# A change to a kernel

A Trainium2 kernel in raw Bass. Each change is traced through the code before it is run; then its result is given, and at the end why.

## The inputs

From the reference program:

~~~python
D_MODEL = 1024
BATCH = 1
SEQ = 256
DEPTH = 2
N_A_LAYERS = DEPTH // 2
N_B_LAYERS = DEPTH - N_A_LAYERS
D_SSM = D_MODEL
SSM_GROUP = 16
N_GROUPS = D_SSM // SSM_GROUP
STATE = 64
N_HEADS = 16
HEAD_DIM = 64
D_ATT = N_HEADS * HEAD_DIM
D_FF = 2816
CONV_W = 3
Q_BLOCK = 128
EPS = 1e-6
DT_MIN = 1e-3
DT_MAX = 1e-1
N_HEADS_A = 16
N_KV_A = 4
HEAD_DIM_A = 64
WINDOW = 128
N_HEADS_B = 8
KEY_DIM_B = 128
VAL_DIM_B = 128
CONV_K = 4
CHUNK = 64
NUM_BUCKETS = 32
MAX_DISTANCE = 128
DN_ALPHA = (2 * DEPTH) ** 0.25
DN_BETA = (8 * DEPTH) ** -0.25
LN_EPS = 1e-5
NORM_EPS = 1e-6
NEG_INF = -1e30
Q_A = N_HEADS_A * HEAD_DIM_A
KV_W = N_KV_A * HEAD_DIM_A
QK_B = N_HEADS_B * KEY_DIM_B
V_B = N_HEADS_B * VAL_DIM_B
CONV_CH = 2 * QK_B + V_B
SPLIT_SIZES = (Q_A, KV_W, KV_W, CONV_CH, N_HEADS_B, N_HEADS_B, V_B, 2 * D_MODEL)
N_IN = sum(SPLIT_SIZES)
SPLIT_POINTS = tuple(int(s) for s in np.cumsum(SPLIT_SIZES)[:-1])
_drawn_inputs = setup_inputs
def setup_inputs(seed=0):
    out = dict(first_inputs(seed))
    for name, value in second_inputs(seed + 1).items():
        if name != "x":
            out[name + "_2"] = value
    return out
def setup_inputs(seed=0):
    import zlib
    import numpy as np
    out = dict(_drawn_inputs(seed))
    spreads = {}
    factors = {'norm_mix': 5.139,
     'norm_ffn': 2.668,
     'norm_kv': 5.112,
     'norm_final': 2.723,
     'ssm_a_re': 8.0,
     'ssm_b_re': 3.231,
     'ssm_b_im': 3.204,
     'ssm_c_re': 3.255,
     'ssm_c_im': 3.207,
     'ffn_conv_b': 7.917,
     'dn_norm_g_2': 6.942,
     'sinks_2': 8.0,
     'rel_bias_2': 3.131}
    for name, (base, spread) in spreads.items():
        noise = np.random.default_rng([zlib.crc32(name.encode()), seed]).standard_normal(out[name].shape)
        drawn = base * np.exp(spread * noise) if base else spread * noise
        out[name] = __import__('jax').numpy.asarray(drawn.astype(out[name].dtype))
    for name, factor in factors.items():
        out[name] = (out[name] * factor).astype(out[name].dtype)
    return out
~~~

## The kernel

This version passes the check below. Parts that the changes do not touch are left out, as marked.

~~~python
import math
from contextlib import ExitStack
import numpy as np
import concourse.bass as bass
from concourse import mybir
F32 = mybir.dt.float32
F32R = mybir.dt.float32r
ALU = mybir.AluOpType
ACT = mybir.ActivationFunctionType
AX_X = mybir.AxisListType.X
P = 128
SEQ = 256
D = 1024
KT = D // P
# ... lines 15 to 17 left out
DEPTH = 2
# ... lines 19 to 23 left out
GROUPS, GH, ST = 64, 16, 64
PAIRS = GROUPS // 2
Q = 4
NC_ = SEQ // Q
A1, A4_, F0, A8_, A16, A32, POWERS = 0, 3, 4, 8, 9, 10, 11
RING = 4
HEADS, HD = 16, 64
# ... lines 31 to 33 left out
LEVELS = 7
N_IN = 7696
BUCKETS = 32
PK, PN = 4, 512
RAW, SPL = 2, 3
TRP = 4
# ... lines 40 to 46 left out
SIDE = CONV_COLS + 3
C_ID, C_LE, C_LT, C_GT, C_ONE = (i * P for i in range(5))
C_LVL = 5 * P
C_PAIR = C_LVL + LEVELS * P
C_NEGU = C_PAIR + 8
C_NEGL = C_NEGU + P
C_EPS = C_NEGL + P
C_SAME = C_EPS + 1
# ... lines 55 to 79 left out
def plan():
    panels, gemms = [], {}
    def add(name, w, index, ktiles, columns):
        cols = []
# ... lines 84 to 123 left out
def build(nc, T, out):
# ... lines 125 to 127 left out
    with es:
        def sb(name, shape, dt=F32, stack=es):
            return stack.enter_context(nc.sbuf_tensor(name, shape, dt))
        sems = {}
        def sem(name):
            if name not in sems:
                sems[name] = es.enter_context(nc.semaphore(name))
            return sems[name]
# ... lines 136 to 141 left out
        xn = sb("xn", [P, TT, D])
        cst = sb("cst", [P, N_CONST])
        cols = sb("cols", [P, 6, 104])
        bdw_hi = sb("bdw_hi", [P, DEPTH, KT, 16], F32R)
        bdw_lo = sb("bdw_lo", [P, DEPTH, KT, 16], F32R)
# ... lines 147 to 150 left out
        snk = sb("snk", [P, DEPTH, HEADS])
        dng = sb("dng", [P, DEPTH, DK])
        def const(at, n=P):
            return cst[:, at:at + n]
        ident = const(C_ID)
        gb = sb("gb", [P, 2, D])
        tb = sb("tb", [P, 2, SEQ])
        s1 = ExitStack()
        uT = sb("uT", [P, KT, SEQ], F32, s1)
        Bm = sb("Bm", [P, 4, 2, PAIRS, 32], F32, s1)
        bu = sb("bu", [P, 2, PAIRS, NC_], F32, s1)
# ... lines 162 to 170 stand in the diff
        s1c.close()
        s1a = ExitStack()
        BT = sb("BT", [P, RING, 4, 2, P], F32, s1a)
        s1a.close()
        s1b = ExitStack()
        CAm = sb("CAm", [P, RING, Q, 2, 4, 32], F32, s1b)
        s1b.close()
        s1.close()
# ... lines 179 to 194 stand in the diff
        hbuf = sb("hbuf", [P, 2, 2, SEQ], F32, s2)
        s2.close()
        s3 = ExitStack()
        kT = sb("kT", [P, KT, SEQ], F32, s3)
        qT = sb("qT", [P, KT, SEQ], F32, s3)
        vn_ = sb("vnat", [P, TT, D], F32, s3)
        SW = 3 * P
        zS = sb("zS", [P, HEADS, SW], F32, s3)
        spS = sb("spS", [P, HEADS, SW], F32, s3)
# ... lines 204 to 233 left out
        acc = [es.enter_context(nc.psum_tensor(f"acc{i}", [P, 1024], F32)) for i in range(2)]
        trp = [es.enter_context(nc.psum_tensor(f"trp{i}", [P, 512], F32)) for i in range(TRP)]
        ftab_d = nc.dram_tensor("ftab_d", (HEADS, P, P), F32, kind="Internal").ap()
        raw_loaded = [sem(f"raw_loaded{i}") for i in range(RAW)]
        hi_ready, lo_ready, panel_used = sem("hi_ready"), sem("lo_ready"), sem("panel_used")
        acc_ready = sem("acc_ready")
        acc_freed = [sem("acc_freed0"), sem("acc_freed1")]
        use, filled = {}, {}
        n_use = n_fill = 0
        def uses(name, count, gemm=None):
            nonlocal n_use, n_fill
            use[name] = n_use
            for j in range(count):
                if gemm:
                    filled[n_use] = (panel_used, gemms[gemm][j][-1] + 1)
                else:
                    n_fill += 1
                    filled[n_use] = (acc_ready, n_fill)
                n_use += 1
        def gemm_uses(name):
            uses(name, len(gemms[name]), name)
# ... lines 255 to 265 stand in the diff
                n_use += 2
            if f + RING < 8:
                uses(f"BT{f + RING}", 1)
        use["y"] = n_use
        n_use += 2
        gemm_uses("glu")
        gemm_uses("up0"), gemm_uses("down0")
        gemm_uses("kv")
        for half in range(2):
            gemm_uses(f"q{half}"), uses(f"z{half}", 4)
        uses("rem", 8), uses("oT", 2)
# ... lines 277 to 305 left out
        def y_tiles(f, n=1):
            return A4(use["y"] + f // 4)[:, f % 4:f % 4 + n]
        def wait_filled(eng, u):
            eng.wait_ge(*filled[u])
        def freed(u):
            return acc_freed[u % 2], 1
# ... lines 312 to 327 left out
        def gain_of(name):
            c0, c1 = cols[:, 0, :], cols[:, 1, :]
            if name.startswith("ln"):
                j, i = int(name[2]), int(name[4])
                at = (i * 3 + j) * 8
                return c0[:, 48 + at:48 + at + 8], c1[:, at:at + 8]
            at = {"mix0": 0, "mix1": 8, "ffn0": 16, "ffn1": 24, "kv": 32, "final": 96}[name]
# ... lines 335 to 345 left out
        def bc(ap, axis, n):
            a = ap.unsqueeze(axis)
            shape = list(a.shape)
            shape[axis] = n
            return a.to_broadcast(shape)
        class Steps:
# ... lines 352 to 356 left out
            def settle(self, but=0):
                self.eng.wait_ge(self.sem, self.n - but)
        def wait_evacuated(eng, u):
            eng.wait_ge(acc_freed[u % 2], u // 2 + 1)
        def rows_of(name):
            src = T[name]
            letters = " ".join("abcd"[:len(src.shape)])
            return src.rearrange(f"{letters} -> ({letters})").rearrange("(r c) -> r c", c=P)
        def parts_of_bu(f, k):
            if f % 2 == 0:
                return trp[k][:, 0:2 * NC_]
            return acc[(use[f"bu{f}"] + k // 2) % 2][:, k % 2 * 512:k % 2 * 512 + 2 * NC_]
        block = es.enter_context(nc.Block())
        @block.sync
        def _(sp):
            sp.dma_start(pn[:, 0, :], T["ssm_a_re"][0].rearrange("(k a) p -> k (a p)", a=2)).then_inc(sem("ssm_a_in"), 16)
# ... lines 373 to 384 stand in the diff
                sp.dma_start(row[:, :, 0, :], T["a_log_2"].partition_broadcast(P)).then_inc(sem("misc_in"), 16)
                sp.dma_start(row[:, :, 1, :], T["dt_bias_2"].partition_broadcast(P)).then_inc(sem("misc_in"), 16)
                sp.dma_start(snk[:, :, :], T["sinks_2"].partition_broadcast(P)).then_inc(sem("misc_in"), 16)
                sp.dma_start(dng[:, :, :], T["dn_norm_g_2"].partition_broadcast(P)).then_inc(sem("misc_in"), 16)
            for p, (w, index, k0, kt, (c0, c1)) in enumerate(panels):
                if p >= n_panels:
                    break
                src = T[w]
# ... lines 393 to 401 stand in the diff
                if p == SPL + 4:
                    sp.wait_ge(sem("CAm_ready"), 16)
                if p == SPL + 6:
                    sp.wait_ge(sem("E_ready"), 4)
                    sp.dma_start(cst[:, P:C_PAIR], T["const_masks"][:, P:C_PAIR]).then_inc(sem("masks_in"), 16)
                slot, half = raw[:, p % RAW, 0:kt, :], PN // 2
                if c1 == c0 + half:
                    sp.dma_start(slot, src[:, :, c0:c0 + PN]).then_inc(raw_loaded[p % RAW], 32)
                else:
                    sp.dma_start(slot[:, :, 0:half], src[:, :, c0:c0 + half]).then_inc(raw_loaded[p % RAW], 16)
                    sp.dma_start(slot[:, :, half:PN], src[:, :, c1:c1 + half]).then_inc(raw_loaded[p % RAW], 16)
            for t in range(TT):
                sp.wait_ge(sem("out_ready"), t + 1)
                sp.dma_start(out[0, t * P:t * P + P, :], x[:, t, :]).then_inc(sem("out_stored"), 16)
            sp.wait_ge(sem("out_stored"), 16 * TT)
        @block.gpsimd
        def _(pool):
# ... lines 419 to 421 left out
            def do(ins):
                step(ins)
                step.settle()
            for i, ((name, n, first),) in enumerate(COLUMN_TILES[2:], 2):
                pool.dma_start(stage[0:n, i, :], rows_of(name)[first:first + n, :]).then_inc(sem("conv_cols_in"), 16)
            nc.gpsimd.memset(Bm[0:ST, :, :, :, GH:32].rearrange("p l r k h -> p (l r k) h"), 0.0).then_inc(sem("Bm_cleared"), 1)
# ... lines 428 to 433 left out
            def load_gain(name):
                if name == "final":
                    pool.dma_start(gb[:, 0, :], T["norm_final"].partition_broadcast(P)).then_inc(sem("gain_in"), 32)
                else:
                    j, i = int(name[2]), int(name[4])
                    pool.dma_start(gb[:, 0, :], T["ln_g_2"][i, j].partition_broadcast(P)).then_inc(sem("gain_in"), 16)
                    pool.dma_start(gb[:, 1, :], T["ln_b_2"][i, j].partition_broadcast(P)).then_inc(sem("gain_in"), 16)
            def less_bias(name):
                bias = gain_of(name)[1]
                for g in range(4):
# ... lines 444 to 447 left out
                    ks = slice(2 * g, 2 * g + 2)
                    tt(hbuf[:, n % 2], xT_hi[:, ks, :].bitcast(F32), bc(bias[:, ks], 2, SEQ), ALU.subtract).then_inc(sem("less_bias"), 1)
            def natural(name):
# ... lines 451 to 460 left out
                pool.sem_inc(sem("xnat_ready"), 1)
# ... lines 462 to 466 left out
            for i in range(DEPTH):
# ... lines 468 to 473 left out
                tt(biasL[:, :, :], biasL[:, :, :], bc(const(C_NEGU), 1, HEADS), ALU.add).then_inc(sem("bias_ready"), 1)
                pool.wait_ge(sem("alo_ready"), 2 * (i + 1))
                for t in range(TT):
                    nc.gpsimd.tensor_copy(Ti[:, t], bc(ident, 1, DH)).then_inc(sem("Ti_init"), 1)
                for t in range(TT):
                    pool.wait_ge(sem("decay_exp"), 2 * (TT * i + t + 1))
                    tt(AT[:, t], AT[:, t], bc(const(C_LE), 1, DH), ALU.mult).then_inc(sem("decay_ready"), 1)
                    do(tt(L[:, t], L[:, t], bc(const(C_GT), 1, DH), ALU.mult))
                    tt(L[:, t], L[:, t], bc(sm[:, 0, t, :], 2, P), ALU.mult).then_inc(sem("decay_ready"), 1)
# ... lines 483 to 505 left out
        def _(act):
# ... lines 507 to 509 left out
            for i, parts in enumerate(COLUMN_TILES[:2]):
                at = 0
                for name, n in parts:
                    act.dma_start(stage[at:at + n, i, :], rows_of(name)[:n, :]).then_inc(sem("cols_in"), 16)
                    at += n
            act.dma_start(relb[:, :], T["rel_bias_2"]).then_inc(sem("buckets_in"), 16)
            act.dma_start(bsel[:, :], T["const_buckets"]).then_inc(sem("buckets_in"), 16)
            def split_hi(p):
                if p >= n_panels:
                    return
                act.wait_ge(raw_loaded[p % RAW], 32 * (p // RAW + 1))
                if p >= SPL:
                    act.wait_ge(panel_used, p - SPL + 1)
                kt = panels[p][3]
                A(w_hi[:, p % SPL, 0:kt, :], raw[:, p % RAW, 0:kt, :], ACT.Copy).then_inc(hi_ready, 1)
            def gemm(name, evacuate, after=None, columns=None):
                for j, ps in enumerate(gemms[name][:columns]):
                    for p in ps[:-1]:
                        split_hi(p + SPL)
                    evacuate(j, use[name] + j)
                    split_hi(ps[-1] + SPL)
                    if after:
                        after(j, use[name] + j)
# ... lines 533 to 535 left out
            def tsplit(name, gain=None, bias=None):
                for g in range(4):
# ... lines 538 to 540 left out
                    if gain is None:
                        A(xT_hi[:, 2 * g:2 * g + 2, :], tr, ACT.Copy).then_inc(sem("xhi_ready"), 2)
# ... lines 543 to 550 left out
            def ffn(f):
# ... lines 552 to 567 left out
                def hidden(j, u):
                    wait_evacuated(act, u)
                    A(hT_hi[:, 2 * j:2 * j + 2, :], hbuf[:, (f * 11 + j) % 2], ACT.Copy).then_inc(sem("hhi_ready"), 1)
# ... lines 571 to 575 left out
            A(par[:, 2, :], acc[u % 2][:, 2 * PAIRS:3 * PAIRS], ACT.Exp).then_inc(*freed(u))
            step.settle()
            act.sem_inc(sem("par_ready"), 1)
# ... lines 579 to 582 left out
            for i, parts in enumerate(COLUMN_TILES):
                n = sum(q[1] for q in parts)
                ins = A(cols[:, i, 0:n], acc[u % 2][:, i * P:i * P + n], ACT.Copy)
                if i < 5:
                    step(ins)
            step.settle()
            ins.then_inc(*freed(u))
            wait_evacuated(act, u)
            act.wait_ge(sem("angle_ready"), 1)
            A(par[:, 11, :], par[:, 4, :], ACT.Sin).then_inc(sem("trig_ready"), 1)
            A(par[:, 6, :], par[:, 4, :], ACT.Sin, scale=0.5).then_inc(sem("trig_ready"), 1)
            split_hi(0)
# ... lines 595 to 608 stand in the diff
                v = acc[u % 2][:, :].rearrange("p (f k a h) -> p f k a h", f=8, k=4, a=2)
                for a in range(2):
                    rows = slice(a * ST, a * ST + ST)
                    step(A(CT[rows, r].rearrange("p (f k) h -> p f k h", f=8), v[rows, :, :, a, :], ACT.Copy, scale=-1.0 if r else 1.0))
                step.settle()
                act.sem_inc(*freed(u))
            act.sem_inc(sem("CT_ready"), 1)
            u = use["ftab"]
            wait_filled(act, u)
# ... lines 618 to 625 stand in the diff
                if f >= RING:
                    act.wait_ge(sem("bu_filled"), 4 * (f - RING + 1))
                A(BT[:, f % RING].rearrange("p l r m -> p (l r m)"), acc[u % 2][:, :], ACT.Copy).then_inc(*freed(u))
            def driven(f):
                act.wait_ge(sem("bu_filled"), 4 * (f + 1))
                if f % 2 == 0:
                    for k in range(4):
                        A(bu[:, :, 4 * f + k, :], parts_of_bu(f, k).rearrange("p (r c) -> p r c", r=2), ACT.Copy).then_inc(sem("bu_copied"), 1)
                    return
                for h in range(2):
# ... lines 636 to 654 stand in the diff
                for a in range(2):
                    rows = slice(a * ST, a * ST + ST)
                    A(CAm[rows, f % RING, :, :, :, a * GH:a * GH + GH].rearrange("p j r k h -> p (j r) k h"),
                      CA[rows, :, :, 4 * f:4 * f + 4, :].rearrange("p j r k h -> p (j r) k h"), ACT.Copy).then_inc(sem("CAm_ready"), 1)
            for f in range(RING):
                step(A(CAm[:, f].rearrange("p j r k c -> p (j r) (k c)"), bc(ident, 1, 2 * Q), ACT.Copy, scale=0.0))
            step.settle()
            act.wait_ge(sem("CA_ready"), 1)
            for f in range(RING):
                cam(f)
            act.wait_ge(sem("ftab_stored"), 16)
            for q in range(4):
# ... lines 667 to 673 left out
                if q % 2:
                    ins.then_inc(*freed(use["y"] + q // 2))
# ... lines 676 to 679 left out
                A(xT_hi[:, 2 * q:2 * q + 2, :], tb[:, :, :], ACT.Copy).then_inc(sem("yhi_ready"), 1)
# ... lines 681 to 691 left out
            def kv(j, u):
# ... lines 693 to 697 left out
                ins.then_inc(*freed(u))
            gemm("kv", kv)
            tsplit("mix1", *gain_of("mix1"))
            for half in range(2):
                def queries(j, u):
                    wait_filled(act, u)
                    A(qT[:, 4 * half:4 * half + 4, :], A4(u), ACT.Copy, scale=HD ** -0.5).then_inc(*freed(u))
# ... lines 705 to 719 left out
            for j in range(2):
                u = use["oT"] + j
                wait_filled(act, u)
                A(xT_hi[:, 4 * j:4 * j + 4, :], A4(u), ACT.Copy).then_inc(sem("ohi_ready"), 1)
# ... lines 724 to 729 left out
            for i in range(DEPTH):
# ... lines 731 to 776 left out
                def gate_columns(j):
                    for t in range(TT):
                        if j < SIDE + 2:
                            to = sz[:, t, (j - SIDE) * PN:(j - SIDE + 1) * PN]
                        else:
                            g, c = divmod(j - SIDE - 2, 2)
                            to = gates[:, t, g, c * PN:(c + 1) * PN]
# ... lines 784 to 873 left out
        def _(dve):
            step = Steps(dve, "dve_steps")
            V_ = nc.vector
            def do(ins):
                step(ins)
                step.settle()
            def split_lo(p):
                if p >= n_panels:
                    return
                dve.wait_ge(hi_ready, p + 1)
                kt = panels[p][3]
                V_.tensor_tensor(w_lo[:, p % SPL, 0:kt, :], raw[:, p % RAW, 0:kt, :], w_hi[:, p % SPL, 0:kt, :].bitcast(F32),
                                 ALU.subtract).then_inc(lo_ready, 1)
            late = []
            def gemm(name, evacuate, after=None, hold=0, columns=None):
                last = gemms[name][:columns][-1][-1]
                for j, ps in enumerate(gemms[name][:columns]):
                    for p in ps[:-1]:
                        if p <= last - hold:
                            split_lo(p + SPL)
                    evacuate(j, use[name] + j)
                    if ps[-1] <= last - hold:
                        split_lo(ps[-1] + SPL)
                    if after:
                        after(j, use[name] + j)
                late.extend(range(last - hold + 1 + SPL, last + 1 + SPL))
# ... lines 900 to 936 left out
            def tsplit(name, gain=None, bias=None):
                for g in range(4):
# ... lines 939 to 941 left out
                    ks = slice(2 * g, 2 * g + 2)
# ... lines 943 to 953 left out
            def add_to_x(name, scale=None, nat=None):
# ... lines 955 to 959 left out
                def evacuate(j, u):
# ... lines 961 to 972 left out
                    add(u, j, slice(1, TT)).then_inc(*freed(u))
# ... lines 974 to 976 left out
            def ffn(f, scale=None, nat=None):
                def gate(j, u):
# ... lines 979 to 988 left out
                    V_.tensor_tensor(h, h, A4(u)[:, 2:4], ALU.mult).then_inc(*freed(u))
                def hidden(j, u):
# ... lines 991 to 993 left out
                    V_.tensor_tensor(hT_lo[:, ts_, :], hbuf[:, hn % 2], hT_hi[:, ts_, :].bitcast(F32), ALU.subtract).then_inc(sem("hlo_ready"), 1)
# ... lines 995 to 999 left out
            V_.memset(Bm[ST:P, :, :, :, 0:GH].rearrange("p l r k h -> p (l r k) h"), 0.0).then_inc(sem("Bm_cleared"), 1)
# ... lines 1001 to 1003 left out
            dve.sem_inc(sem("mag_in"), 1)
# ... lines 1005 to 1009 left out
            dve.sem_inc(sem("angle_ready"), 1)
# ... lines 1011 to 1018 left out
            for t in range(TT):
                ts(xn[:, t, :], x[:, t, :], nrm[:, 3, t:t + 1], None, ALU.mult).then_inc(sem("xn_ready"), 1)
# ... lines 1021 to 1023 left out
            def powers(to, of, n, by):
                t1, t2 = (tmpv[:, i, 0:n * 2 * PAIRS].rearrange("p (n r k) -> p n r k", n=n, r=2) for i in range(2))
# ... lines 1026 to 1036 left out
            negated(A1, A1 + 1)
            step(tt(pr(4), pr(3), pr(0), ALU.mult))
            step(tt(pr(7), im, pr(1), ALU.mult))
            step(tt(pr(8), im, pr(0), ALU.mult))
            do(tt(pr(2), pr(3), pr(1), ALU.mult))
            step(tt(pr(4), pr(4), pr(7), ALU.add))
            do(tt(pr(8), pr(8), pr(2), ALU.subtract))
            step(tt(W[:, F0, 0, :], pr(4), pr(9), ALU.mult))
            do(tt(W[:, F0, 2, :], pr(8), pr(9), ALU.mult))
            negated(F0, F0 + 1)
# ... lines 1047 to 1055 stand in the diff
                step(tt(wide[0], b_n[:, :, :, :], bc(bc(W[:, F0 + lag, 0, :], 1, 2), 3, GH), ALU.mult))
                do(tt(wide[1], b_n[:, ::-1], bc(W[:, F0 + lag, 1:3, :], 3, GH), ALU.mult))
                for a in range(2):
# ... lines 1059 to 1121 stand in the diff
                ks = slice(2 * q, 2 * q + 2)
                V_.tensor_tensor(xT_lo[:, ks, :], tb[:, :, :], xT_hi[:, ks, :].bitcast(F32), ALU.subtract).then_inc(sem("ylo_ready"), 1)
            def glu(j, u):
                dve.wait_ge(sem("glu_gate"), j + 1)
                h = hbuf[:, j % 2]
                V_.tensor_tensor(h, h, A2(u)[:, :, 0:PN // 2], ALU.mult).then_inc(*freed(u))
                wait_evacuated(dve, u)
                xs = x[:, :, j * PN // 2:(j + 1) * PN // 2]
                V_.tensor_tensor(xs, xs, h, ALU.add).then_inc(sem("glu_added"), 1)
# ... lines 1131 to 1145 left out
            for i in range(4):
                half = i // 2
                if i % 2 == 0:
                    gemm(f"q{half}", lambda j, u: None)
                    for n in range(4):
# ... lines 1151 to 1154 left out
                        V_.tensor_copy(zS[:, hs, :], v).then_inc(*freed(u))
# ... lines 1156 to 1161 left out
                V_.tensor_tensor(diagonal(spS, hs), diagonal(spS, hs), bc(bc(const(C_LT), 1, 2), 1, 4), ALU.mult).then_inc(sem("sp_ready"), 1)
            for i in range(8):
# ... lines 1164 to 1167 left out
                V_.tensor_tensor(zS[:, hs, :], zS[:, hs, :], v, ALU.subtract).then_inc(*freed(u))
                wait_evacuated(dve, u)
                V_.tensor_copy(mv[:, 0, 0:1], zS[:, 2 * i, 0:1]).then_inc(sem("logw_ready"), 1)
            for i in range(8):
                hs = slice(2 * i, 2 * i + 2)
                dve.wait_ge(sem("wexp_ready"), i + 1)
                V_.tensor_tensor(diagonal(zS, hs), diagonal(zS, hs), bc(bc(const(C_LT), 1, 2), 1, 2), ALU.mult).then_inc(sem("w_ready"), 1)
            for j in range(2):
                u = use["oT"] + j
                dve.wait_ge(sem("ohi_ready"), j + 1)
                V_.tensor_tensor(xT_lo[:, 4 * j:4 * j + 4, :], A4(u), xT_hi[:, 4 * j:4 * j + 4, :].bitcast(F32), ALU.subtract).then_inc(*freed(u))
# ... lines 1179 to 1395 left out
        def _(pe):
            mm = nc.tensor.matmul
            def claim(u):
                if u >= 2:
                    pe.wait_ge(acc_freed[u % 2], u // 2)
                return acc[u % 2]
# ... lines 1402 to 1406 left out
            def features(name, j, u, src, n0=0, n1=4, ready=None):
                out = A4(u)
                claim(u)
                for i, p in enumerate(gemms[name][j]):
                    pe.wait_ge(lo_ready, p + 1)
                    _, _, k0, kt, _ = panels[p]
                    if ready and j == 0:
                        ready(k0, kt)
                    for n in range(n0, n1):
                        for k in range(kt):
                            c = slice(n * P, n * P + P)
                            w = (w_hi[:, p % SPL, k, c], w_lo[:, p % SPL, k, c])
                            a = (src[0][:, k0 + k, :], src[1][:, k0 + k, :])
                            ins = product(out[:, n], (w, a), i == 0 and k == 0 and n % 2 == 0, i == len(gemms[name][j]) - 1 and k == kt - 1)
                    if n1 == 4:
                        ins.then_inc(panel_used, 1)
                    else:
                        values(name, j, u, src, p, i)
# ... lines 1425 to 1453 left out
            xT, hT = (xT_hi, xT_lo), (hT_hi, hT_lo)
            def xT_ready(name):
                return lambda k0, kt: pe.wait_ge(sem("xlo_ready"), 8 * tsplits[name] + k0 + kt)
            def stay_warm(bank, n):
                for _ in range(n):
                    mm(bank[:, 0:512], ident, cst[:, 0:512], start=True, stop=True, skip_group_check=True)
            def turn(name, src, ready, value):
# ... lines 1461 to 1463 left out
                for g in range(4):
                    n = 4 * tsplits[name] + g
                    if n >= TRP:
                        pe.wait_ge(sem("xlo_ready"), 2 * (n - TRP + 1))
# ... lines 1468 to 1484 left out
            for q in range(2):
                nc.tensor.transpose(a[:, q * PAIRS:(q + 1) * PAIRS], pn[:, q, :], cst[0:PAIRS, C_ID:C_ID + PAIRS])
            for h in range(2):
                ins = mm(a[h * ST:h * ST + ST, 2 * PAIRS:3 * PAIRS], pn[:, 2, h:h + 1].to_broadcast([PAIRS, ST]), cst[0:PAIRS, C_ID:C_ID + PAIRS],
                         start=True, stop=True, skip_group_check=True)
            ins.then_inc(acc_ready, 1)
            pe.wait_ge(sem("cols_in"), 16 * sum(len(t) for t in COLUMN_TILES[:2]))
            pe.wait_ge(sem("conv_cols_in"), 16 * len(COLUMN_TILES[2:]))
            a = claim(use["cols"])
            for i, parts in enumerate(COLUMN_TILES):
                n = sum(q[1] for q in parts)
                ins = nc.tensor.transpose(a[:, i * P:i * P + n], stage[0:n, i, :], cst[0:n, C_ID:C_ID + n])
# ... lines 1497 to 1502 stand in the diff
                for f in range(8):
                    ins = nc.tensor.transpose(a[:, f * P:f * P + P], c_n[:, r, f].rearrange("p a b -> p (a b)"), ident)
                ins.then_inc(acc_ready, 1)
# ... lines 1506 to 1514 stand in the diff
                        ins = nc.tensor.transpose(a[:, at:at + P], Bm[:, lag, r, 4 * f:4 * f + 4, :].rearrange("p k c -> p (k c)"), ident)
                ins.then_inc(acc_ready, 1)
            def driven(f):
                if f % 2:
                    claim(use[f"bu{f}"])
# ... lines 1520 to 1580 stand in the diff
                tokens("glu", j, use["glu"] + j, xT, lambda k0, kt: pe.wait_ge(sem("ylo_ready"), (k0 + kt) // 2))
            pe.wait_ge(sem("masks_in"), 32)
            turn_norm("ffn0")
            ffn(0, "ffn0")
            turn_norm("kv")
            for j in range(2):
                features("kv", j, use["kv"] + j, xT, ready=xT_ready("kv"))
            for j in range(2, 4):
                tokens("kv", j, use["kv"] + j, xT)
            turn_norm("kv", "mix1")
            for i in range(8):
# ... lines 1592 to 1598 left out
                for h in range(2):
                    rows = slice(HD * h, HD * h + HD)
                    mm(a[:, h * 512:h * 512 + SEQ], kT[rows, i, 0:P], qT[rows, i, :], start=True, stop=True, skip_group_check=True)
                    ins = mm(a[:, h * 512 + SEQ:h * 512 + SW], kT[rows, i, P:SEQ], qT[rows, i, P:SEQ], start=True, stop=True, skip_group_check=True)
                ins.then_inc(acc_ready, 1)
            stay_warm(claim(use["rem"]), 8)
            for i in range(8):
# ... lines 1606 to 1613 left out
                ins.then_inc(acc_ready, 1)
            for j in range(2):
# ... lines 1616 to 1625 left out
                ins.then_inc(acc_ready, 1)
# ... lines 1627 to 1633 left out
            for i in range(DEPTH):
# ... lines 1635 to 1643 left out
                pe.wait_ge(sem("bdw_ready"), 1)
# ... lines 1645 to 1650 left out
                ins.then_inc(acc_ready, 1)
                def scores(n):
                    u = use[f"s{i}_{n}"]
                    a = claim(u)
                    for h in range(2):
                        rows = slice(HD * h, HD * h + HD)
                        mm(a[:, h * 512:h * 512 + P], qaT[rows, n, 0:P], kaT[rows, n // 2, 0:P], start=True, stop=True, skip_group_check=True)
                        ins = mm(a[:, h * 512 + P:h * 512 + 3 * P], qaT[rows, n, P:SEQ], kaT[rows, n // 2, :], start=True, stop=True, skip_group_check=True)
                    ins.then_inc(acc_ready, 1)
# ... lines 1660 to 1667 left out
                def attend(n):
# ... lines 1669 to 1671 left out
                    for h in range(2):
                        rows = slice(HD * h, HD * h + HD)
# ... lines 1674 to 1721 left out
                def rows(u, src):
# ... lines 1723 to 1813 left out
~~~

## The check

Each version is built for the chip and then run in the instruction-level simulator with its race detector on. The run must end, and the outputs must be finite and agree with the reference within bounds. A version can fail by a data race, a semaphore race, a deadlock, NaN or inf, wrong values, a read of memory that it has not written, or a refusal by the build. The simulator fills memory that was never written with NaN and refuses most reads of bytes that still belong to an earlier tile.

## Change 1, to the kernel above

~~~diff
--- before.py
+++ after.py
@@ -162,9 +162,10 @@
         CT = sb("CT", [P, 2, PAIRS, GH], F32, s1)
         Kbd = sb("Kbd", [P, 2, Q, P], F32, s1)
         tmpv = sb("tmpv", [P, 2, 1024], F32, s1)
-        bsel = sb("bsel", [BUCKETS, P], F32, s1)
-        relb = sb("relb", [BUCKETS, HEADS], F32, s1)
+        Dsel = sb("Dsel", [P, 8, GH], F32, s1)
         s1c = ExitStack()
+        bsel = sb("bsel", [BUCKETS, P], F32, s1c)
+        relb = sb("relb", [BUCKETS, HEADS], F32, s1c)
         bdw = sb("bdw", [P, DEPTH, KT, 16], F32, s1c)
         b_n = sb("b_n", [P, 2, PAIRS, GH], F32, s1c)
         pn = sb("pn", [PAIRS, 3, P], F32, s1c)
@@ -179,16 +180,17 @@
         stage = uT[:, 0:3, :].rearrange("p a (b c) -> p (a b) c", c=P)
         c_n = gb[:, :, :].rearrange("p r (f d s) -> p r f d s", f=8, d=2)
         CA = raw[:, :, :, :].rearrange("p s k n -> p (s k n)").rearrange("p (j r k h) -> p j r k h", j=Q, r=2, h=GH)
-        E = Bm[:, 0:2].rearrange("p l r k c -> p (l r k c)").rearrange("p (r k c) -> p r k c", r=2, c=NC_)
+        E = Bm[:, 0:2].rearrange("p l r k c -> p (l r k c)").rearrange("p (r k q c) -> p r k q c", r=2, k=PAIRS, c=8)
+        bq = bu[:, :, :, :].rearrange("p r k (q c) -> p r k q c", c=8)
         W = cst[:, P:P + POWERS * 4 * PAIRS].rearrange("p (q s k) -> p q s k", s=4, k=PAIRS)
         tb_flat = tb[:, :, :].rearrange("p a t -> p (a t)")
         par = tb_flat[:, 0:12 * PAIRS].rearrange("p (q k) -> p q k", k=PAIRS)
         ftab = tb_flat[0:HEADS, 12 * PAIRS:12 * PAIRS + P]
-        V1 = xn[:, :, :].rearrange("p t (k c) -> p t k c", c=NC_ // 2)
+        V1 = xn[:, :, :].rearrange("p t (k q c) -> p t k q c", q=4, c=8)
         gb_flat = gb[:, :, :].rearrange("p r d -> p (r d)")
-        V2 = gb_flat[:, 0:1024].rearrange("p (r k c) -> p r k c", r=2, c=NC_ // 4)
+        V2 = gb_flat[:, 0:1024].rearrange("p (r k q c) -> p r k q c", r=2, q=2, c=8)
         V3 = gb_flat[:, 1024:1536].rearrange("p (r k c) -> p r k c", r=2, c=NC_ // 8)
-        Dsel = gb_flat[:, 1536:1536 + 8 * GH].rearrange("p (f h) -> p f h", f=8)
+        lags = gb_flat[:, 1536:2048].rearrange("p (f l h) -> p f l h", f=8, l=Q)
         s2 = ExitStack()
         hT_hi = sb("hT_hi", [P, FT, SEQ], F32R, s2)
         hT_lo = sb("hT_lo", [P, FT, SEQ], F32R, s2)
@@ -255,11 +257,10 @@
         uses("par", 1)
         uses("cols", 1)
         gemm_uses("ssm_in0")
+        gemm_uses("ssm_in1")
         uses("CT", 2)
         uses("ftab", 1)
-        gemm_uses("ssm_in1")
-        for f in range(RING):
-            uses(f"BT{f}", 1)
+        uses("BT", 4)
         for f in range(8):
             if f % 2:
                 use[f"bu{f}"] = n_use
@@ -373,12 +374,13 @@
             sp.dma_start(pn[:, 1, :], T["ssm_a_im"][0].rearrange("(k a) p -> k (a p)", a=2)).then_inc(sem("ssm_a_in"), 16)
             sp.dma_start(pn[:, 2, 0:2], T["ssm_log_dt"][0].rearrange("(k a) -> k a", a=2)).then_inc(sem("ssm_a_in"), 16)
             sp.dma_start(x[:, :, :], T["x"][0].rearrange("(t p) d -> p t d", p=P)).then_inc(sem("x_in"), 16)
-            def mixer_parameters():
+            def input_map():
+                for r, name in enumerate(("ssm_b_re", "ssm_b_im")):
+                    sp.dma_start(b_n[:, r, :, :], T[name][0].rearrange("(k a) p h -> (a p) k h", a=2)).then_inc(sem("ssm_b_in"), 16)
+            def output_map():
                 for r, name in enumerate(("ssm_c_re", "ssm_c_im")):
                     for dup in range(2):
                         sp.dma_start(c_n[:, r, :, dup, :], T[name][0].rearrange("(f q) h p -> (q h) f p", q=8)).then_inc(sem("ssm_c_in"), 16)
-                for r, name in enumerate(("ssm_b_re", "ssm_b_im")):
-                    sp.dma_start(b_n[:, r, :, :], T[name][0].rearrange("(k a) p h -> (a p) k h", a=2)).then_inc(sem("ssm_b_in"), 16)
                 sp.dma_start(cst[:, C_PAIR:], T["const_masks"][:, C_PAIR:]).then_inc(sem("masks_in"), 16)
             def parameters():
                 sp.dma_start(bdw[:, :, :, :], T["w_in_2"][:, :, 4608:4624].rearrange("i (k p) n -> p i k n", p=P)).then_inc(sem("bdw_in"), 16)
@@ -393,9 +395,10 @@
                 for i in index:
                     src = src[i]
                 src = src[k0 * P:(k0 + kt) * P, :].rearrange("(k p) n -> p k n", p=P)
-                if p == 1:
-                    mixer_parameters()
-                if p == RAW:
+                if p == 2:
+                    input_map()
+                if p == 4:
+                    output_map()
                     parameters()
                 if p >= RAW:
                     sp.wait_ge(lo_ready, p - RAW + 1)
@@ -595,14 +598,14 @@
             tsplit("mix0", *gain_of("mix0"))
             for p in range(1, SPL):
                 split_hi(p)
-            act.wait_ge(sem("bdw_in"), 16)
-            A(bdw_hi[:, :, :, :], bdw[:, :, :, :], ACT.Copy).then_inc(sem("bdw_hi_ready"), 1)
             def ssm_in(j):
                 def evacuate(_, u):
                     wait_filled(act, u)
                     A(uT[:, 4 * j:4 * j + 4, :], A4(u), ACT.Copy).then_inc(*freed(u))
                 return evacuate
-            gemm("ssm_in0", ssm_in(0))
+            ssm_in(0)(0, use["ssm_in0"])
+            split_hi(3)
+            ssm_in(1)(0, use["ssm_in1"])
             for r in range(2):
                 u = use["CT"] + r
                 wait_filled(act, u)
@@ -618,8 +621,17 @@
             A(ftab, acc[u % 2][0:HEADS, 0:P], ACT.Copy).then_inc(*freed(u))
             wait_evacuated(act, u)
             act.dma_start(ftab_d, bc(ftab, 1, P)).then_inc(sem("ftab_stored"), 16)
-            gemm("ssm_in1", ssm_in(1))
-            act.wait_ge(sem("masks_in"), 16)
+            split_hi(4)
+            act.wait_ge(sem("bdw_in"), 16)
+            A(bdw_hi[:, :, :, :], bdw[:, :, :, :], ACT.Copy).then_inc(sem("bdw_hi_ready"), 1)
+            for lag in range(4):
+                u = use["BT"] + lag
+                wait_filled(act, u)
+                A(BT[:, :, lag], acc[u % 2][:, :].rearrange("p (f r m) -> p f r m", f=RING, r=2), ACT.Copy).then_inc(*freed(u))
+                if lag == 1:
+                    split_hi(5)
+            act.wait_ge(sem("K_ready"), 4)
+            A(lags.rearrange("p f l h -> p (f l h)"), trp[0][:, :], ACT.Copy).then_inc(sem("lags_ready"), 1)
             def turned_inputs(f):
                 u = use[f"BT{f}"]
                 wait_filled(act, u)
@@ -636,19 +648,19 @@
                     u = use[f"bu{f}"] + h
                     v = acc[u % 2][:, :].rearrange("p (k n) -> p k n", k=2)[:, :, 0:2 * NC_].rearrange("p k (r c) -> p r k c", r=2)
                     A(bu[:, :, 4 * f + 2 * h:4 * f + 2 * h + 2, :], v, ACT.Copy).then_inc(*freed(u))
-            for f in range(RING):
-                turned_inputs(f)
             for f in range(8):
                 driven(f)
                 if f + RING < 8:
                     turned_inputs(f + RING)
-            for f in range(8):
-                act.wait_ge(sem("K_ready"), 4 * (f + 1))
-                if f >= 2:
-                    act.wait_ge(sem("within_done"), f - 1)
-                v = trp[f % TRP][:, 0:Q * GH].rearrange("p (l h) -> p l h", l=Q)
+                if f == 1:
+                    split_hi(6)
+            act.wait_ge(sem("masks_in"), 16)
+            act.wait_ge(sem("lags_ready"), 1)
+            for h in range(4):
+                if h:
+                    act.wait_ge(sem("within_done"), 2 * h)
                 for g in range(8):
-                    A(Kbd[:, f % 2, :, g * GH:g * GH + GH], v, ACT.Copy, scale=const(C_PAIR + g, 1)).then_inc(sem("Kbd_ready"), 1)
+                    A(Kbd[:, :, :, g * GH:g * GH + GH], lags[:, 2 * h:2 * h + 2], ACT.Copy, scale=const(C_PAIR + g, 1)).then_inc(sem("Kbd_ready"), 1)
             def cam(f):
                 if f >= RING:
                     act.wait_ge(sem("across_done"), 4 * (f - RING + 1))
@@ -1047,9 +1059,10 @@
             split_lo(0)
             tsplit("mix0", *gain_of("mix0"))
             powers(1, 0, 1, 0)
+            split_lo(1)
             powers(2, 0, 2, 1)
-            split_lo(1)
             powers(F0 + 1, 0, 3, F0)
+            split_lo(2)
             dve.wait_ge(sem("ssm_b_in"), 32)
             wide = [tmpv[:, i, :].rearrange("p (r k h) -> p r k h", r=2, h=GH) for i in range(2)]
             def input_rows(lag):
@@ -1059,63 +1072,73 @@
                     rows = slice(a * ST, a * ST + ST)
                     step(tt(Bm[rows, lag, :, :, a * GH:a * GH + GH], wide[0][rows], wide[1][rows], ALU.add))
                 step.settle()
+                dve.sem_inc(sem("Bm_ready"), 1)
             dve.wait_ge(sem("Bm_cleared"), 2)
             input_rows(0)
-            split_lo(2)
             dve.wait_ge(sem("bdw_hi_ready"), 1)
             V_.tensor_tensor(bdw_lo[:, :, :, :], bdw[:, :, :, :], bdw_hi[:, :, :, :].bitcast(F32), ALU.subtract).then_inc(sem("bdw_ready"), 1)
+            split_lo(3)
             input_rows(1)
-            split_lo(3)
             input_rows(2)
             input_rows(3)
-            dve.sem_inc(sem("Bm_ready"), 1)
+            split_lo(4)
+            dve.wait_ge(sem("bdw_hi_ready"), 1)
+            V_.tensor_tensor(bdw_lo[:, :, :, :], bdw[:, :, :, :], bdw_hi[:, :, :, :].bitcast(F32), ALU.subtract).then_inc(sem("bdw_ready"), 1)
             powers(A8_, A4_, 1, A4_)
             powers(A16, A8_, 1, A8_)
             powers(A32, A16, 1, A16)
             dve.wait_ge(sem("masks_in"), 16)
-            wait_filled(dve, use["CT"] + 1)
             wait_evacuated(dve, use["cols"])
-            tt(Dsel, bc(const(C_SAME, GH), 1, 8), bc(cols[:, 0, 40:48], 2, GH), ALU.mult).then_inc(sem("Dsel_ready"), 1)
-            for p in range(4, SPL + 4):
-                split_lo(p)
+            tt(Dsel[:, :, :], bc(const(C_SAME, GH), 1, 8), bc(cols[:, 0, 40:48], 2, GH), ALU.mult).then_inc(sem("Dsel_ready"), 1)
+            split_lo(5)
+            split_lo(6)
             dve.wait_ge(sem("CT_ready"), 1)
-            for j in range(Q):
+            def output_rows(j):
                 step(tt(wide[0], CT[:, :, :, :], bc(bc(W[:, A1 + j, 0, :], 1, 2), 3, GH), ALU.mult))
                 do(tt(wide[1], CT[:, ::-1], bc(W[:, A1 + j, 2:4, :], 3, GH), ALU.mult))
                 do(tt(CA[:, j], wide[0], wide[1], ALU.add))
-            dve.sem_inc(sem("CA_ready"), 1)
             def advance(to, old, new, power, ks=slice(0, PAIRS)):
-                n, c = ks.stop - ks.start, to.shape[-1]
-                t1, t2 = (tmpv[:, i, 0:2 * n * c].rearrange("p (r k c) -> p r k c", r=2, c=c) for i in range(2))
-                step(tt(t1, old, bc(bc(W[:, power, 0, ks], 1, 2), 3, c), ALU.mult))
-                step(tt(t2, old[:, ::-1], bc(W[:, power, 1:3, ks], 3, c), ALU.mult))
-                step.settle(1)
+                n, c = ks.stop - ks.start, to.shape[-2] * 8
+                t1, t2 = (tmpv[:, i, 0:2 * n * c].rearrange("p (r k q c) -> p r k q c", r=2, k=n, c=8) for i in range(2))
+                q = c // 8
+                for r in range(2 if q > 1 else 1):
+                    rs = slice(r, r + 1) if q > 1 else slice(0, 2)
+                    shape = [P, rs.stop - rs.start, n, q, 8]
+                    step(tt(t1[:, rs], old[:, rs], bc(bc(bc(W[:, power, 0, ks], 1, shape[1]), 3, q), 4, 8), ALU.mult))
+                for r in range(2 if q > 1 else 1):
+                    rs = slice(r, r + 1) if q > 1 else slice(0, 2)
+                    other = old[:, 1 - r:2 - r] if q > 1 else old[:, ::-1]
+                    step(tt(t2[:, rs], other, bc(bc(W[:, power, 1:3, ks][:, rs], 3, q), 4, 8), ALU.mult))
+                step.settle(2 if q > 1 else 1)
                 do(tt(t1, t1, new, ALU.add))
                 do(tt(to, t1, t2, ALU.add))
             for g in range(4):
+                output_rows(g)
                 dve.wait_ge(sem("bu_copied"), 4 * (g + 1))
                 wait_evacuated(dve, use[f"bu{2 * g + 1}"])
                 wait_evacuated(dve, use[f"bu{2 * g + 1}"] + 1)
                 ks = slice(8 * g, 8 * g + 8)
-                advance(V1[:, :, ks, :], bu[:, :, ks, 0::2], bu[:, :, ks, 1::2], A4_, ks)
+                advance(V1[:, :, ks], bq[:, :, ks, 0::2], bq[:, :, ks, 1::2], A4_, ks)
+            dve.sem_inc(sem("CA_ready"), 1)
             advance(V2, V1[:, :, :, 0::2], V1[:, :, :, 1::2], A8_)
-            advance(V3, V2[:, :, :, 0::2], V2[:, :, :, 1::2], A16)
-            dve.wait_ge(sem("K_ready"), 32)
-            step(V_.memset(E[:, :, :, 0], 0.0))
-            do(V_.tensor_copy(E[:, :, :, 8], V3[:, :, :, 0]))
+            advance(V3.unsqueeze(3), V2[:, :, :, 0:1], V2[:, :, :, 1:2], A16)
+            dve.wait_ge(sem("K_ready"), 4)
+            wait_filled(dve, use["BT7"])
+            step(V_.memset(E[:, :, :, 0, 0], 0.0))
+            do(V_.tensor_copy(E[:, :, :, 0, 1], V3[:, :, :, 0]))
             t1, t2 = (tmpv[:, i, 0:2 * PAIRS].rearrange("p (r k) -> p r k", r=2) for i in range(2))
-            for c in range(2, NC_ // 8):
-                e = E[:, :, :, 8 * (c - 1)]
+            for c in range(2, 8):
+                e = E[:, :, :, 0, c - 1]
                 step(tt(t1, e, bc(W[:, A32, 0, :], 1, 2), ALU.mult))
                 step(tt(t2, e[:, ::-1], W[:, A32, 1:3, :], ALU.mult))
                 step.settle(1)
                 do(tt(t1, t1, V3[:, :, :, c - 1], ALU.add))
-                do(tt(E[:, :, :, 8 * c], t1, t2, ALU.add))
-            advance(E[:, :, :, 4::8], E[:, :, :, 0::8], V2[:, :, :, 0::2], A16)
+                do(tt(E[:, :, :, 0, c], t1, t2, ALU.add))
+            advance(E[:, :, :, 4:5], E[:, :, :, 0:1], V2[:, :, :, 0:1], A16)
             advance(E[:, :, :, 2::4], E[:, :, :, 0::4], V1[:, :, :, 0::2], A8_)
             for g in range(4):
                 ks = slice(8 * g, 8 * g + 8)
-                advance(E[:, :, ks, 1::2], E[:, :, ks, 0::2], bu[:, :, ks, 0::2], A4_, ks)
+                advance(E[:, :, ks, 1::2], E[:, :, ks, 0::2], bq[:, :, ks, 0::2], A4_, ks)
                 dve.sem_inc(sem("E_ready"), 1)
             for q in range(4):
                 dve.wait_ge(sem("yhi_ready"), q + 1)
@@ -1497,6 +1520,7 @@
             ins.then_inc(acc_ready, 1)
             turn_norm("mix0")
             features("ssm_in0", 0, use["ssm_in0"], xT, ready=xT_ready("mix0"))
+            features("ssm_in1", 0, use["ssm_in1"], xT)
             pe.wait_ge(sem("ssm_c_in"), 64)
             for r in range(2):
                 a = claim(use["CT"] + r)
@@ -1506,9 +1530,9 @@
             pe.wait_ge(sem("buckets_in"), 32)
             a = claim(use["ftab"])
             mm(a[0:HEADS, 0:P], relb[:, :], bsel[:, :], start=True, stop=True).then_inc(acc_ready, 1)
-            features("ssm_in1", 0, use["ssm_in1"], xT)
             def turned_inputs(f):
                 a = claim(use[f"BT{f}"])
+                stay_warm(a, 1)
                 for lag in range(4):
                     for r in range(2):
                         at = (2 * lag + r) * P
@@ -1520,61 +1544,66 @@
                     claim(use[f"bu{f}"] + 1)
                 elif f:
                     pe.wait_ge(sem("bu_copied"), 2 * f)
-                wait_evacuated(pe, use[f"BT{f}"])
+                wait_evacuated(pe, use["BT"] + 3 if f < RING else use[f"BT{f}"])
                 for lag in (3, 2, 1, 0):
                     for r in range(2):
                         for k in range(4):
                             rows = slice(32 * k, 32 * k + 32)
-                            ins = mm(parts_of_bu(f, k)[:, r * NC_:(r + 1) * NC_], BT[rows, f % RING, lag, r, :], uT[rows, f, 3 - lag::4],
+                            ins = mm(parts_of_bu(f, k)[:, r * NC_:(r + 1) * NC_], BT[rows, f % RING, lag, r, :], u_phases[rows, f, :, :, 3 - lag],
                                      start=lag == 3 and r == 0, stop=lag == 0, skip_group_check=True)
                             if lag == 0 and r == 1:
                                 ins.then_inc(sem("bu_filled"), 1)
-            pe.wait_ge(sem("Bm_ready"), 1)
-            for f in range(RING):
-                turned_inputs(f)
+            u_phases = uT[:, :, :].rearrange("p f (c q j) -> p f q c j", c=8, q=8)
+            def response(lag):
+                o = trp[0][:, :].rearrange("p (f l h) -> p f l h", f=8, l=Q)
+                for f in range(8):
+                    for r in range(2):
+                        for k in range(4):
+                            rows, pair = slice(32 * k, 32 * k + 32), 4 * f + k
+                            mm(o[rows, f, lag, :], Bm[:, lag, r, pair, :], CT[:, r, pair, :], start=lag == f == r == 0, stop=r == 1, skip_group_check=True)
+                    if lag == 3:
+                        for k in range(4):
+                            rows = slice(32 * k, 32 * k + 32)
+                            mm(o[rows, f, 0, :], ident[:, rows], Dsel[:, f, :], start=False, stop=True, skip_group_check=True)
+                pe.sem_inc(sem("K_ready"), 1)
+            pe.wait_ge(sem("CT_ready"), 1)
+            for lag in range(4):
+                stay_warm(claim(use["BT"] + lag), 3)
+                pe.wait_ge(sem("Bm_ready"), lag + 1)
+                a = claim(use["BT"] + lag)
+                for f in range(RING):
+                    for r in range(2):
+                        at = (2 * f + r) * P
+                        ins = nc.tensor.transpose(a[:, at:at + P], Bm[:, lag, r, 4 * f:4 * f + 4, :].rearrange("p k c -> p (k c)"), ident)
+                ins.then_inc(acc_ready, 1)
+                if lag == 3:
+                    pe.wait_ge(sem("Dsel_ready"), 1)
+                response(lag)
             wait_evacuated(pe, use["ssm_in0"])
             wait_evacuated(pe, use["ssm_in1"])
+            pe.wait_ge(sem("lags_ready"), 1)
             for f in range(8):
                 driven(f)
                 if f + RING < 8:
                     turned_inputs(f + RING)
-            def response(f):
-                if f >= TRP:
-                    pe.wait_ge(sem("Kbd_ready"), 8 * (f - TRP + 1))
-                o = trp[f % TRP][:, 0:Q * GH].rearrange("p (l h) -> p l h", l=Q)
-                for lag in range(Q):
-                    for r in range(2):
-                        for k in range(4):
-                            rows, pair = slice(32 * k, 32 * k + 32), 4 * f + k
-                            mm(o[rows, lag, :], Bm[:, lag, r, pair, :], CT[:, r, pair, :], start=lag == 0 and r == 0, stop=r == 1, skip_group_check=True)
-                for k in range(4):
-                    rows = slice(32 * k, 32 * k + 32)
-                    mm(o[rows, 0, :], ident[:, rows], Dsel[:, f, :], start=False, stop=True, skip_group_check=True).then_inc(sem("K_ready"), 1)
-            pe.wait_ge(sem("CT_ready"), 1)
-            pe.wait_ge(sem("Dsel_ready"), 1)
-            pe.wait_ge(sem("bu_copied"), 16)
-            for f in range(TRP):
-                response(f)
             for f in range(8):
                 if f % 4 == 0:
                     claim(use["y"] + f // 4)
                 y = y_tiles(f)[:, 0].rearrange("p (c j) -> p c j", j=Q)
                 uc = uT[:, f, :].rearrange("p (c j) -> p c j", j=Q)
-                pe.wait_ge(sem("Kbd_ready"), 8 * (f + 1))
+                pe.wait_ge(sem("Kbd_ready"), 8 * (f // 2 + 1))
                 for j in range(Q):
                     ins = mm(y[:, :, j:Q], Kbd[:, f % 2, j, :], uc[:, :, 0:Q - j], start=j == 0 and f % 2 == 0, stop=False, skip_group_check=True)
                 ins.then_inc(sem("within_done"), 1)
-                if f < 8 - TRP:
-                    response(f + TRP)
             for f in range(8):
-                y = y_tiles(f)[:, 0].rearrange("p (c j) -> p c j", j=Q)
+                y = y_tiles(f)[:, 0].rearrange("p (c q j) -> p q c j", q=8, j=Q)
                 pe.wait_ge(sem("CAm_ready"), 2 * (f + 1))
                 pe.wait_ge(sem("E_ready"), f // 2 + 1)
                 for j in range(Q):
                     for r in range(2):
                         for k in range(4):
                             rows = slice(32 * k, 32 * k + 32)
-                            ins = mm(y[rows, :, j], CAm[:, f % RING, j, r, k, :], E[:, r, 4 * f + k, :], start=False, stop=r == 1, skip_group_check=True)
+                            ins = mm(y[rows, :, :, j], CAm[:, f % RING, j, r, k, :], E[:, r, 4 * f + k], start=False, stop=r == 1, skip_group_check=True)
                             if j == Q - 1 and r == 1:
                                 ins.then_inc(sem("across_done"), 1)
             for j in range(4):
~~~

### Trace

1. The diff in order.
- SBUF: `Dsel` becomes its own tensor. `bsel`/`relb` move to `s1c`. `E`, `bq`, `V1`, `V2` get a split chunk axis. `lags` takes `gb_flat[:, 1536:2048]`.
- Uses: `ssm_in1` moves before `CT`; the four `BT{f}` uses become `uses("BT", 4)`.
- SP: `input_map()` at p == 2, `output_map()` and `parameters()` at p == 4.
- ACT: the two ssm evacuations are direct calls; `bdw_hi` moves behind them, `CT` and `ftab`; `BT` is evacuated per lag; `lags` feeds `Kbd`.
- DVE: `split_lo` calls move, `Bm_ready` counts per lag, a second `bdw_lo` block appears, `advance` is rewritten.
- PE: `ssm_in1` follows `ssm_in0`; `response` runs per lag in `trp[0]`, with `K_ready` from `pe.sem_inc`; `driven`, `y` and `E` are re-indexed.

2. SBUF space and overlays. `s1` loses 512 + 64 bytes and gains 8·16·4 = 512. `s1c` gains 576: with bdw 1024, b_n 4096 and pn 1536 it is 7232 bytes, below BT's 4·4·2·128·4 = 16384 at the same base. The scopes grow by nothing. Views: 32·4·8 = 1024 fits one `xn` row, 2·32·2·8 = 1024 fits `V2`, 8·4·16 = 512 fits `lags`. Sizes agree.

3. Uses. PE claims ssm_in0, ssm_in1, CT, CT, ftab, then BT four times, in the order of `uses`. ACT evacuates ssm_in0, ssm_in1, CT, ftab, BT in the same order. The accumulator slots are consistent.

4. Panel numbers. `PK, PN = 4, 512` and KT = 8 give two k-panels per 512-column gemm, so ssm_in0 owns panels 0 and 1, ssm_in1 owns 2 and 3. The removed `for p in range(4, SPL + 4)` had DVE finish panels 4, 5, 6 = SPL more than these four, which confirms it. Hence `filled[use["ssm_in1"]] = (panel_used, 4)`.

5. SP feed. p = 0 and 1 load freely. At p = 2, `input_map()` is issued first, then `lo_ready >= 1`. p = 3 needs `lo_ready >= 2`. At p = 4, `parameters()` is issued before the wait `lo_ready >= 3`. DVE runs `split_lo(0)`, `split_lo(1)`, `split_lo(2)` before `dve.wait_ge(sem("ssm_b_in"), 32)`, and ACT's hi halves of 0, 1, 2 come before ssm evacuation. Panel 2's load needs only lo 0. So b_n arrives, raw 3 arrives, and bdw is loaded; no stall comes from SP.

6. ACT trip. It splits hi 0, 1, 2, then `ssm_in(0)(0, ...)` waits for `panel_used >= 2`. PE needs `lo_ready` 1 and 2, which exist. Next `split_hi(3)` waits for raw slot 1 at 64 and `panel_used >= 1`; both hold. Then `ssm_in(1)(0, use["ssm_in1"])` executes `wait_filled`, i.e. `panel_used >= 4`.

7. PE trip. `features("ssm_in1", ...)` for p = 2 waits for `lo_ready >= 3`: met. For p = 3 it waits for `pe.wait_ge(lo_ready, p + 1)`, i.e. 4. Question: does DVE reach `split_lo(3)` without ACT's later work?

8. DVE trip. After `split_lo(2)` comes `input_rows(0)`. Then the context lines, which the diff leaves standing: `dve.wait_ge(sem("bdw_hi_ready"), 1)` and the first `bdw_lo` subtraction. Only after them comes `+ split_lo(3)`. The diff also adds a second copy of the same two lines after `split_lo(4)`, so the old copy was not moved but duplicated. `lo_ready` is 3 when DVE reaches the first wait.

9. Who raises `bdw_hi_ready`? The old `A(bdw_hi[...]).then_inc(sem("bdw_hi_ready"), 1)` before ssm_in is deleted. The new one stands after ssm_in(0), `split_hi(3)`, ssm_in(1), CT, ftab and `split_hi(4)`. No other printed line increments it. The cycle is:
- DVE waits for `bdw_hi_ready >= 1`; ACT raises it after `ssm_in(1)`.
- ACT in `ssm_in(1)` waits for `panel_used >= 4`.
- PE raises `panel_used` to 4 after `lo_ready >= 4`.
- DVE raises `lo_ready` to 4 by `split_lo(3)`, behind its wait.

A wait blocks its own queue, since each engine has one instruction stream. Nothing breaks the ring on any schedule: all three engines stop, with semaphores at `lo_ready` 3, `panel_used` 3, `bdw_hi_ready` 0. Before the change ACT wrote `bdw_hi` ahead of both evacuations, so the same DVE wait was harmless.

10. Even past that, `split_hi(4)` also precedes `bdw_hi` and needs raw 4 (SP waits for `lo_ready >= 3`, met) and `panel_used >= 2`, so it adds no second cycle. The second `bdw_lo` block would write the same values again and take `bdw_ready` to 2, while PE waits for 1. That is an extra, unordered increment, met only later.

11. `pe.sem_inc(sem("K_ready"), 1)` follows matmuls with no completion wait. The Trainium skill's PSUM page says a sequencer increment can fire while the matmul is in flight, so ACT's copy of `trp[0]` could race. After lag 3's transposes PE has no attached signal for `response(3)`. That is a real suspicion, but it lies behind the ring of step 9.

12. New operands. `advance` on `V1` writes r, (k q), c: `bq` has k step 64 and q step 16 count 4, which merge, so three free dimensions remain. The broadcast terms are taken one r at a time, leaving k and the two zero steps of q and c. `E[:, r, 4f+k]` is [128, 8, 8] against `y[rows, :, :, j]` of [32, 8, 8]; chunk = 8c + q on both sides and in `u_phases`. Shapes match. `Kbd[:, :, :, 16 cols]` is [P, 2, 4, 16] and `lags[:, 2h:2h+2]` is the same; `Kbd_ready` reaches 8(h+1), as PE's `8 * (f // 2 + 1)` asks. No refusal shows.

13. Weighing. The ring of step 9 holds on every schedule and is met near the start, before the `K_ready` increment, the doubled `bdw_ready` or any new recurrence. The forecast is that the run ends in a deadlock between DVE, ACT and PE.

Verdict before the run: it deadlocks (chance of passing: 3 in 100).

### Result

The version deadlocked.

~~~text
DeadlockException: Deadlock detected!
simulate(): machine quiescent with 49 timeline(s) still parked — deadlock:
  core 0 I-1145: parked on SemWait { wait: SyncWait { sync_type: semaphore, id: 104, ant_name: Some("panel_used"), wait_mode: sem_ge_imm, wait_value: Some(4), wait_reg: None }, receive_overhead_ns: 8 }
  core 0 I-3409: parked on SemWait { wait: SyncWait { sync_type: semaphore, id: 151, ant_name: Some("bdw_hi_ready"), wait_mode: sem_ge_imm, wait_value: Some(1), wait_reg: None }, receive_overhead_ns: 7 }
  core 0 I-6451: parked on SemWait { wait: SyncWait { sync_type: semaphore, id: 103, ant_name: Some("lo_ready"), wait_mode: sem_ge_imm, wait_value: Some(4), wait_reg: None }, receive_overhead_ns: 29 }
[cut]
~~~

## Trying a fix

Step 9 holds: `panel_used` 4, `bdw_hi_ready` 1 and `lo_ready` 4 park ACT, DVE, PE; the message is cut. Remove the early `bdw_lo` copy. Also needed: a DVE-to-ACT order before BT overwrites `b_n` and `bdw`, and, by step 11, `K_ready` on completed matmuls.

~~~diff
--- before.py
+++ after.py
@@ -625,4 +625,5 @@
             act.wait_ge(sem("bdw_in"), 16)
             A(bdw_hi[:, :, :, :], bdw[:, :, :, :], ACT.Copy).then_inc(sem("bdw_hi_ready"), 1)
+            act.wait_ge(sem("bdw_ready"), 1)
             for lag in range(4):
                 u = use["BT"] + lag
@@ -1076,6 +1077,4 @@
             dve.wait_ge(sem("Bm_cleared"), 2)
             input_rows(0)
-            dve.wait_ge(sem("bdw_hi_ready"), 1)
-            V_.tensor_tensor(bdw_lo[:, :, :, :], bdw[:, :, :, :], bdw_hi[:, :, :, :].bitcast(F32), ALU.subtract).then_inc(sem("bdw_ready"), 1)
             split_lo(3)
             input_rows(1)
@@ -1565,6 +1564,7 @@
                         for k in range(4):
                             rows = slice(32 * k, 32 * k + 32)
-                            mm(o[rows, f, 0, :], ident[:, rows], Dsel[:, f, :], start=False, stop=True, skip_group_check=True)
-                pe.sem_inc(sem("K_ready"), 1)
+                            ins = mm(o[rows, f, 0, :], ident[:, rows], Dsel[:, f, :], start=False, stop=True, skip_group_check=True)
+                            if f == 7:
+                                ins.then_inc(sem("K_ready"), 1)
             pe.wait_ge(sem("CT_ready"), 1)
             for lag in range(4):
~~~

`split_lo(3)` now precedes the only `bdw_hi_ready` wait, opening the ring. BT shares bytes with `b_n` and `bdw`; ACT's `bdw_ready` wait follows every DVE read of both and needs from ACT only work already issued, the `bdw_hi` copy included, so it adds no cycle. Four last matmuls, one per output quadrant, raise `K_ready` to the awaited 4. The re-indexed matmul shapes, the new recurrence and left-out lines remain unproved, so a hidden second fault is the main risk. Chance of passing: 72 in 100.

The patched version passed the check.

The pass confirms that the three-engine ring was the deadlock and that the patched order runs to correct outputs; it was not run on a chip. The patch cures the fault. No run tested the `bdw_ready` wait or the `K_ready` hunk alone. The wait gives up the overlap of ACT's first `BT` copies with `input_rows(1)` to `(3)`; moving `b_n` and `bdw` off `BT`'s bytes would be the other mend.

## Why change 1 failed

The rule comes from the code: each engine runs its own stream in order, so a wait holds everything behind it. Before the change, `A(bdw_hi...)` stood ahead of both ssm evacuations, so DVE's early wait was harmless.

The Trainium skill's page on hangs lists an unsatisfiable set of semaphore waits as a cause, so a chip would hang too (not run).

The trace in hindsight. Step 9 decided it. Step 2 compared sizes and left out lifetimes: `BT` reuses the bytes of `b_n` and `bdw`, and `Bm_ready` per lag lets ACT write `BT[:, :, 0]` while `input_rows(1)` to `(3)` may still read `b_n`. Before the change `Bm_ready` came once, after all four lags. The patched version orders this by ACT's `bdw_ready` wait. It also replaces step 11's `pe.sem_inc` by four matmuls that carry the increment. Whether either place would have failed was not run. Step 10 is wrong on two points. The second `bdw_ready` increment is not unordered: it follows, in DVE's own stream, the one that PE's wait counts, so it is safe. And the second copy need not write the same values, because nothing orders it before ACT's `BT` writes over `bdw`. The early copy is gone in the patched version, and the `bdw_ready` wait orders the remaining one.

To carry over. When a producer is moved later in one engine's stream, find every wait on its semaphore, old copies included, and check that nothing the producer now depends on stands behind such a wait. When a single ready signal is split into stages, also recheck buffers that share bytes with the inputs still being read.
